# A change to a kernel

A Trainium2 kernel in Tile for eight cores. Each change is traced through the code before it is run; then its result is given, and at the end why.

## The inputs

From the reference program:

~~~python
D_MODEL = 2048
BATCH = 1
SEQ = 256
DEPTH = 2
N_MIXERS = 2
N_GLA = (DEPTH + N_MIXERS - 1) // N_MIXERS
N_NA = DEPTH // N_MIXERS
GRID_W = 64
GLA_HEADS = 4
GLA_DK = D_MODEL // 2
GLA_DV = D_MODEL
GLA_DK_HEAD = GLA_DK // GLA_HEADS
GLA_DV_HEAD = GLA_DV // GLA_HEADS
GLA_GATE_RANK = 16
GLA_GATE_TEMP = 16.0
GLA_CHUNK = 64
NA_HEADS = 16
NA_HEAD_DIM = D_MODEL // NA_HEADS
NA_MAX_KR = 8
NA_KC = 16
NA_NCB = GRID_W // NA_KC
D_FF = 11 * D_MODEL // 4
CONV_W = 3
LN_EPS = 1e-5
RMS_EPS = 1e-6
NEG_INF = -1e9
DEEPNORM_ALPHA = (2.0 * DEPTH) ** 0.25
DEEPNORM_BETA = (8.0 * DEPTH) ** -0.25
kernel_name = "hybrid_gla_natten_convffn_deepnorm"
_drawn_inputs = setup_float32
def setup_float32(seed: int = 0) -> dict:
    key = jax.random.key(0)
    ks = jax.random.split(key, 17)
    f32 = jnp.float32
    def nrm(k, shape, s):
        return jax.random.normal(k, shape, f32) * s
    x = nrm(ks[0], (BATCH, SEQ, D_MODEL), 1.0)
    gla_cols = 2 * GLA_DK + 2 * GLA_DV + 2 * GLA_GATE_RANK
    col = jnp.arange(gla_cols)
    gla_scale = jnp.where((col >= 2 * GLA_DK) & (col < 2 * GLA_DK + GLA_DV), DEEPNORM_BETA, 1.0).astype(f32)
    gla_w_in = nrm(ks[1], (N_GLA, D_MODEL, gla_cols), D_MODEL ** -0.5) * gla_scale
    gla_w_gate_up = nrm(ks[2], (N_GLA, 2, GLA_GATE_RANK, GLA_DK), GLA_GATE_RANK ** -0.5)
    gla_b_gate = nrm(ks[3], (N_GLA, 2, GLA_DK), 0.01)
    gla_norm_g = 1.0 + nrm(ks[4], (N_GLA, GLA_DV_HEAD), 0.02)
    gla_w_out = nrm(ks[5], (N_GLA, GLA_DV, D_MODEL), GLA_DV ** -0.5 * DEEPNORM_BETA)
    na_col = jnp.arange(3 * D_MODEL)
    na_scale = jnp.where(na_col >= 2 * D_MODEL, DEEPNORM_BETA, 1.0).astype(f32)
    na_w_in = nrm(ks[6], (N_NA, D_MODEL, 3 * D_MODEL), D_MODEL ** -0.5) * na_scale
    na_rpb = nrm(ks[7], (N_NA, NA_HEADS, 2 * NA_MAX_KR - 1, 2 * NA_KC - 1), 0.05)
    na_w_out = nrm(ks[8], (N_NA, D_MODEL, D_MODEL), D_MODEL ** -0.5 * DEEPNORM_BETA)
    ffn_w_up = nrm(ks[9], (DEPTH, D_MODEL, 2 * D_FF), D_MODEL ** -0.5)
    ffn_conv_w = nrm(ks[10], (DEPTH, CONV_W, 2 * D_FF), CONV_W ** -0.5)
    ffn_conv_b = nrm(ks[11], (DEPTH, 2 * D_FF), 0.01)
    ffn_w_down = nrm(ks[12], (DEPTH, D_FF, D_MODEL), D_FF ** -0.5 * DEEPNORM_BETA)
    ln_mix_g = 1.0 + nrm(ks[13], (DEPTH, D_MODEL), 0.02)
    ln_mix_b = nrm(ks[14], (DEPTH, D_MODEL), 0.02)
    ln_ffn_g = 1.0 + nrm(ks[15], (DEPTH, D_MODEL), 0.02)
    ln_ffn_b = nrm(ks[16], (DEPTH, D_MODEL), 0.02)
    return {"x": x,
            "gla_w_in": gla_w_in, "gla_w_gate_up": gla_w_gate_up, "gla_b_gate": gla_b_gate,
            "gla_norm_g": gla_norm_g, "gla_w_out": gla_w_out,
            "na_w_in": na_w_in, "na_rpb": na_rpb, "na_w_out": na_w_out,
            "ffn_w_up": ffn_w_up, "ffn_conv_w": ffn_conv_w, "ffn_conv_b": ffn_conv_b, "ffn_w_down": ffn_w_down,
            "ln_mix_g": ln_mix_g, "ln_mix_b": ln_mix_b, "ln_ffn_g": ln_ffn_g, "ln_ffn_b": ln_ffn_b}
def setup_float32(seed=0):
    import zlib
    import numpy as np
    out = dict(_drawn_inputs(seed))
    spreads = {}
    factors = {'gla_b_gate': 8.0, 'gla_norm_g': 25.796, 'na_rpb': 34.051, 'ffn_conv_b': 8.0}
    for name, (base, spread) in spreads.items():
        noise = np.random.default_rng([zlib.crc32(name.encode()), seed]).standard_normal(out[name].shape)
        drawn = base * np.exp(spread * noise) if base else spread * noise
        out[name] = __import__('jax').numpy.asarray(drawn.astype(out[name].dtype))
    for name, factor in factors.items():
        out[name] = (out[name] * factor).astype(out[name].dtype)
    return out
def setup_inputs():
    return {k: jnp.asarray(v).astype(jnp.bfloat16) for k, v in setup_float32(0).items()}
~~~

## The kernel

This version passes the check below. Parts that the changes do not touch are left out, as marked.

~~~python
import numpy as np
import ml_dtypes
import concourse.bass as bass
import concourse.tile as tile
from concourse import mybir
from concourse.replica_groups import get_cc_xor_peer_info
BF = mybir.dt.bfloat16
F32 = mybir.dt.float32
A = mybir.AluOpType
AF = mybir.ActivationFunctionType
X = mybir.AxisListType.X
ET = mybir.EngineType
D = 2048
DFF = 5632
ALPHA = 4.0 ** 0.25
RING_A = 18
RING_B = 2
INFLIGHT = 512
GROUP = [list(range(8))]
def input_shard_spec():
    s8 = ("core_a", "core_b", "hbm")
    return {
        "gla_w_out": (None, None, s8),
        "na_w_out": (None, None, s8),
        "ffn_w_down": (None, None, s8),
        "na_rpb": (None, s8, None, None),
    }
# ... lines 28 to 45 left out
def kernel(tc, ins, outs):
# ... lines 47 to 49 left out
    pid = nc.sync.partition_id()
# ... lines 51 to 55 left out
    with es:
        cp = es.enter_context(tc.sbuf_pool(name="const", bufs=1))
# ... lines 58 to 61 left out
        gp = glast.enter_context(tc.sbuf_pool(name="gla", bufs=1))
# ... lines 63 to 65 left out
        def bank(shape=(128, 258), dt=F32):
            return pm.tile(list(shape), dt, tag="mm", name="mm")
        def aux(shape, dt=F32):
            return pa.tile(list(shape), dt, tag="aux", name="aux")
        def mm(o, l, r, start, stop):
            return pe.matmul(o, l, r, start=start, stop=stop)
# ... lines 72 to 75 left out
        RINGS = {"A": RING_A, "B": RING_B}
# ... lines 77 to 79 left out
        smalls = []
        gate = []
        def sync_dep(inst, on, why):
            tc.add_manual_dep(
                inst.ins, on.ins.name,
                mybir.DependencyInfo(mybir.DependencyClass.Sync, mybir.DependencyReason.DATA),
                reason=why)
        def throttled(inst, kb):
            ahead = 0
            for prev, w in reversed(recent):
                if ahead >= (768 if state["next"] in wide else state["inflight"]):
                    sync_dep(inst, prev, "load order")
                    break
                ahead += w
            while gate:
                sync_dep(inst, gate.pop(), "load hold")
            recent.append((inst, kb))
        def small(n=1):
            for _ in range(n):
                if smalls and state["next"] >= smalls[0][2]:
                    o_, i_, _ = smalls.pop(0)
                    sp.dma_start(out=o_, in_=i_)
        def pump(upto=None):
            if upto is not None:
                state["limit"] = order[upto] + 1 if upto in order else len(loads)
            while state["next"] < min(len(loads), state["limit"]):
                nm, ring, parts = loads[state["next"]]
                used = sum(1 for j in range(state["prefix"], state["next"]) if ring_of[j] == ring)
                if ring is not None and used >= RINGS[ring]:
                    break
                if ring is None:
                    t = slots[nm[:-1]]
                elif ring == "A":
                    t = wpa.tile([128, 2048], BF, tag="wa", name="wa")
                else:
                    t = wpb.tile([128, 8, 960], BF, tag="wb", name="wb")
                slots[nm] = t
                for dst, src in parts:
                    d_ = dst(t)
                    throttled(sp.dma_start(out=d_, in_=src), int(np.prod(d_.shape)) // 512)
                    if state["smalls"]:
                        small()
                state["next"] += 1
        def done(*names):
            for n in names:
                state["done"].add(order[n])
                if n + "x" in order:
                    state["done"].add(order[n + "x"])
            while state["prefix"] in state["done"]:
                state["prefix"] += 1
            pump()
        SPLIT = {"go0": 1, "go1": 1, "u0c0": 3}
        def add_load(nm, parts, ring="A"):
            n = SPLIT.get(nm, len(parts))
            order[nm] = len(loads)
            ring_of.append(ring)
            loads.append((nm, ring, parts[:n]))
            if parts[n:]:
                add_load(nm + "x", parts[n:], None)
        def v8(t):
            return t[:].rearrange("q (r c) -> q r c", r=8)
        def halves(s):
            return [((lambda h: (lambda t: v8(t)[:, 4 * h:4 * h + 4, :]))(h), s[:, 4 * h:4 * h + 4, :]) for h in range(2)]
        def blk256(nm, src_rows):
            for p in range(2):
                add_load(f"{nm}{p}", halves(src_rows(p)))
        def kview(w2d, c0, n):
            return w2d[:, bass.ds(c0, n)].rearrange("(r p q) c -> q p r c", r=8, p=2, q=128)
        gw = ins["gla_w_in"][0]
        hq = pid * 128
        for nm, c0 in (("gk", (pid // 2) * 256 + 1024), ("gq", (pid // 2) * 256)):
            v = kview(gw, c0, 256)[:, bass.ds(pid % 2, 1)].rearrange("q o r c -> q (o r) c")
            add_load(nm, halves(v))
        for nm, c0 in (("gv", pid * 256 + 2048), ("gg", pid * 256 + 4096)):
            v = kview(gw, c0, 256)
            blk256(nm, lambda p, v=v: v[:, p])
        vo = ins["gla_w_out"][0].rearrange("(r p q) c -> q p r c", r=8, p=2, q=128)
        blk256("go", lambda p, v=vo: v[:, p])
        def add_ffn(l):
            up = ins["ffn_w_up"][l]
            for p in range(2):
                for s, nm in ((0, "a"), (1, "b")):
                    add_load(f"u{l}{nm}{p}", halves(kview(up, pid * 704 + s * DFF, 256)[:, p]))
                parts = []
                for s in range(2):
                    for k in range(4):
                        v = kview(up, pid * 704 + s * DFF + 256, 448)[:, p]
                        parts.append(((lambda k, s: (lambda t: t[:, 2 * k:2 * k + 2, 512 * s:512 * s + 448]))(k, s), v[:, 2 * k:2 * k + 2, :]))
                add_load(f"u{l}c{p}", parts, "B")
            dn = ins["ffn_w_down"][l].rearrange("(r x) c -> r x c", r=8)
            for i in range(5):
                add_load(f"d{l}{i}", halves(dn[:, i * 128:i * 128 + 128, :].rearrange("r q c -> q r c")))
            add_load(f"d{l}5", [
                ((lambda j: (lambda t: t[:, 256 * j:256 * j + 256]))(j),
                 dn[:, 640 + 16 * j:656 + 16 * j, :]) for j in range(4)])
        bfc = cp.tile([128, bfc_np.shape[1]], BF, name="bfc")
        flipb = bfc[:, 0:128]
        mfb = bfc[:, 128:256]
        mbb = bfc[:, 256:384]
        validb = bfc[:, 384:448]
        bigb = bfc[:, 448:512]
        identt = cp.tile([128, 128], BF, name="identt")
        identb = identt[:]
        identf = cp.tile([128, 128], F32, name="identf")
        onesb = cp.tile([128, 2], BF, name="onesb")
        pexp = cp.tile([128, 2], F32, name="pexp")
        xtok = gp.tile([128, 2, 2048], BF, name="xtok")
        wlr = gp.tile([128, 16, 32], BF, name="wlr")
        gup = gp.tile([32, 2, 128], BF, name="gup")
        smr = gp.tile([18, 128], BF, name="smr")
        gbr = gp.tile([2, 128], BF, name="gbr")
        cvr = gp.tile([22, 4, 128], BF, name="cvr")
        lnr = gp.tile([128, 128], BF, name="lnr")
        ngc = gp.tile([128, 2], F32, name="ngc")
        fgrow = cp.tile([128, 256], BF, name="fgrow")
        fbrow = cp.tile([128, 256], BF, name="fbrow")
        biasr = [cp.tile([128, 384], BF, name=f"biasr{h}") for h in range(2)]
        dve.memset(gup[:], 0.0)
        dve.memset(onesb[:], 1.0)
        dve.memset(pexp[:], -0.5)
        warm = cp.tile([128, 2], F32, name="warm")
        def preload(f):
            act.activation(warm[:, 0:1], pexp[:, 0:1], f)
        preload(AF.Softplus)
        KH = [gp.tile([128, 1280], BF, name=f"KH{z}") for z in range(2)]
        smb = gp.tile([128, 256], F32, name="smb")
# ... lines 206 to 211 left out
        x2 = ins["x"][0]
        act.dma_start(out=identb, in_=idb_d[:, :])
        pida = nc.scalar.partition_id()
        for hh in range(2):
            for t in range(2):
                throttled(sp.dma_start(out=xtok[:, t, 1024 * hh:1024 * hh + 1024],
                                       in_=x2[128 * t:128 * t + 128, 1024 * hh:1024 * hh + 1024]), 256)
        sp.dma_start(out=wlr[:], in_=gw[:, 6144:6176].rearrange("(k q) c -> q k c", q=128))
        pump("gk")
        for z in range(2):
            sp.dma_start(out=gup[16 * z:16 * z + 16, z, :], in_=ins["gla_w_gate_up"][0, z, :, bass.ds(hq, 128)])
        sp.dma_start(out=gbr[:], in_=ins["gla_b_gate"][0, :, bass.ds(hq, 128)])
        pump("gq")
        state["inflight"] = INFLIGHT
        state["smalls"] = True
        smalls.append((bfc[:], bfc_d[:, :], 0))
        psm = [(smr[16:18, :], ins["gla_norm_g"][0:1, bass.ds((pidp % 2) * 256, 256)].rearrange("l (d q) -> (l d) q", q=128))]
        for i, nm in enumerate(("ln_mix_g", "ln_mix_b", "ln_ffn_g", "ln_ffn_b")):
            psm.append((smr[4 * i:4 * i + 4, :], ins[nm][:, bass.ds(pidp * 256, 256)].rearrange("l (d q) -> l d q", q=128)))
        for i, nm in enumerate(("ln_mix_g", "ln_mix_b", "ln_ffn_g", "ln_ffn_b")):
            smalls.append((lnr[32 * i:32 * i + 32, :], ins[nm].rearrange("l (c q) -> (l c) q", q=128), 0))
        for l in range(2):
            w, b = ins["ffn_conv_w"][l], ins["ffn_conv_b"][l:l + 1]
            for j0, jn, src in ((0, 3, w), (3, 1, b)):
                for s in range(2):
                    smalls.append((cvr[11 * l + 5 * s:11 * l + 5 * s + 5, j0:j0 + jn, :],
                                   src[:, bass.ds(pid * 704 + s * DFF, 640)].rearrange("j (t q) -> t j q", q=128), 0))
                    smalls.append((cvr[11 * l + 10:11 * l + 11, j0:j0 + jn, 64 * s:64 * s + 64],
                                   src[:, bass.ds(pid * 704 + s * DFF + 640, 64)].unsqueeze(0), 0))
        for o_, i_ in psm:
            pool_e.dma_start(out=o_, in_=i_)
        rp = ins["na_rpb"][0]
        for hd in range(2):
            for hf in range(2):
                smalls.append((biasr[hd][64 * hf:64 * hf + 64, :].rearrange("q (j c) -> q j c", j=6),
                               bass.AP(tensor=rp.tensor, offset=hd * 465 + (5 - hf) * 31 - 48, ap=[[1, 64], [31, 6], [1, 64]]), 16))
        smalls.append((fgrow[:], ins["ln_ffn_g"][1:2, bass.ds(pid * 256, 256)].to_broadcast([128, 256]), 20))
        smalls.append((fbrow[:], ins["ln_ffn_b"][1:2, bass.ds(pid * 256, 256)].to_broadcast([128, 256]), 20))
        add_ffn(0)
        wide = range(order["u0c1"], order["d01"])
        nw = ins["na_w_in"][0]
        for nm, c0 in (("nq", pid * 256), ("nk", pid * 256 + 2048), ("nv", pid * 256 + 4096)):
            v = kview(nw, c0, 256)
            blk256(nm, lambda p, v=v: v[:, p])
        vo1 = ins["na_w_out"][0].rearrange("(r p q) c -> q p r c", r=8, p=2, q=128)
        blk256("no", lambda p, v=vo1: v[:, p])
        add_ffn(1)
        pump("go0")
        def wv(nm):
            return v8(slots[nm])
        OG = [wk.tile([128, 8, 256], BF, name=f"OG{p}") for p in range(2)]
        YB = [[cp.tile([128, 8, 272], BF, name=f"Y{s}{p}") for p in range(2)] for s in range(2)]
        YB.append(YB[0])
        STG = [cp.tile([128, 8, 4], F32, name=f"STG{i}") for i in range(3)]
        SSX = cp.tile([128, 2], F32, name="SSX")
        hbuf = [cp.tile([128, 260], BF, name=f"hb{i}") for i in range(4)]
        junk = wk.tile([128, 256], F32, name="junk")
        prm = cp.tile([128, 128], F32, name="prm")
        prma = cp.tile([128, 16], F32, name="prma")
        lnp = cp.tile([128, 128], BF, name="lnp")
        xo = [cp.tile([128, 2, 256], F32, name=f"xo{i}") for i in range(2)]
        xga = cp.tile([128, 2, 256], F32, name="xga")
        y32 = cp.tile([128, 2, 256], F32, name="y32")
        yg = [wk.tile([128, 256], BF, name=f"yg{p}") for p in range(2)]
        ybq = [wk.tile([128, 2, 256], BF, name=f"ybq{p}") for p in range(2)]
        RB = cp.tile([128, 2, 256], F32, name="RB")
        stp = [wk.tile([128, 4], F32, name=f"stp{i}") for i in range(2)]
        es2 = ExitStack()
        def open_coll(n, shared):
            c = es2.enter_context(tc.collective(replica_groups=GROUP, shared_outs=[s[:] for s in shared], sems=n))
            return {"cc": c, "sems": list(c.sems)}
        def bcast(C, dst, src, pattern="R p f -> S p R f", acq=None, sizes=None):
            sem = C["sems"].pop(0)
            inc = C["cc"].remote_dma_broadcast_einops(dst, src, remote_sem=sem, repeat=pattern, **({"sizes": sizes} if sizes else {}))
            inst = C["cc"].last_trigger
            C["cc"].wait_inc(sem, inc, acquire=[dst if acq is None else acq])
            return inst
        def pair_send(C, items):
            sems = [C["sems"].pop(0) for _ in items]
            for arm in tc.SwitchCoreId([ET.Pool]):
                peer = get_cc_xor_peer_info(arm.logical, 1, node_id_4=arm.node_id_4)
                for (dst, src), sem in zip(items, sems):
                    C["cc"].remote_dma(dst, src, remote_sem=sem, pid=peer.peer_pid, routing_id=peer.peer_routing_id,
                                       dma_engine_mask=peer.peer_dma_mask)
            for (dst, src), sem in zip(items, sems):
                C["cc"].wait_inc(sem, 16, acquire=[dst])
        for h in hbuf:
            pool_e.memset(h[:], 0.0)
        ATX = [gp.tile([128, 256], BF, name=f"ATX{i}") for i in range(2)]
        XR = [gp.tile([128, 1, 256], F32, name=f"XR{o}") for o in range(2)]
        C = open_coll(11, [XR[0], XR[1], SSX, OG[0], OG[1], YB[0][0], YB[0][1], STG[0]] + ATX)
        warmb = cp.tile([128, 256], BF, name="warmb")
        dve.memset(warmb[:], 0.0)
        pidv = nc.vector.partition_id()
        def warm_pe(n, ps=None):
            ps = bank((128, 256)) if ps is None else ps
            for _ in range(n):
                mm(ps[:], warmb[:, 0:128], warmb[:], True, True)
        warm_pe(6)
        pool_e.tensor_copy(identf[:], identb)
        xT = gp.tile([128, 2, 8, 256], BF, name="xT")
        for rr in range(2):
            for p in range(2):
                ps = bank((128, 4, 256), BF)
                for r4 in range(4):
                    r = rr * 4 + r4
                    for t in range(2):
                        pe.transpose(ps[:, r4, 128 * t:128 * t + 128], xtok[:, t, r * 256 + p * 128:r * 256 + p * 128 + 128], identb)
                if p == 0:
                    act.activation(xT[:, p, 4 * rr:4 * rr + 4, :], ps[:], AF.Copy)
                else:
                    dve.tensor_copy(xT[:, p, 4 * rr:4 * rr + 4, :], ps[:])
        lrps = bank((32, 256))
# ... lines 325 to 330 left out
        lrT = gp.tile([32, 256], BF, name="lrT")
        dve.tensor_copy(lrT[:], lrps[:])
        tps = aux((128, 2), BF)
        pe.transpose(tps[:], gbr[:], identb[0:2, 0:2])
        bg = gp.tile([128, 2], F32, name="bg")
        dve.tensor_scalar(out=bg[:], in0=tps[:], scalar1=-1.0, scalar2=0.0, op0=A.mult, op1=A.add)
        sps = gp.tile([128, 2, 256], F32, name="sps")
        ps = bank((128, 2, 256))
        for z in range(2):
            mm(ps[:, z, :], gup[:, z, :], lrT[:], True, True)
        for z in range(2):
            act.activation(sps[:, z, :], ps[:, z, :], AF.Softplus, bias=bg[:, z:z + 1], scale=-1.0)
        preload(AF.Exp)
        XS = [gp.tile([128, 1, 256], F32, name=f"XS{o}") for o in range(2)]
        qkps = [None, None]
        def xsend(o):
            act.activation(XS[o][:], qkps[o][:, bass.ds(1 - pida % 2, 1), :], AF.Copy)
            pair_send(C, [(XR[o][:], XS[o][:])])
        for o, nm in ((1, "gk"), (0, "gq")):
            qkps[o] = bank((128, 2, 256))
            for c in range(2):
                for r in range(8):
                    mm(qkps[o][:, c:c + 1, :], wv(nm)[:, r, 128 * c:128 * c + 128], xT[:, bass.ds(part, 1), r, :], r == 0, r == 7)
            if o == 1:
                xsend(o)
        done("gk", "gq")
        cum = gp.tile([128, 2, 256], F32, name="cum")
        for z in range(2):
            dve.tensor_tensor_scan(out=cum[:, z, :], data0=smb[:], data1=sps[:, z, :], initial=0.0, op0=A.mult, op1=A.add)
        EP = gp.tile([128, 2, 256], F32, name="EP")
        EM = gp.tile([128, 2, 256], F32, name="EM")
        dl = gp.tile([128, 2, 4], F32, name="dl")
        def exps(z):
            act.activation(EP[:, z, :], cum[:, z, :], AF.Exp, scale=-1.0 / 16.0)
            act.activation(EM[:, z, :], cum[:, z, :], AF.Exp, scale=1.0 / 16.0)
            e = 63 if z == 0 else 0
            act.activation(dl[:, z, :].unsqueeze(2), cum[:, z, :].rearrange("p (n s) -> p n s", s=64)[:, :, e:e + 1],
                           AF.Exp, scale=-1.0 / 16.0)
        exps(0)
        c4 = cum[:, 1, :].rearrange("p (n s) -> p n s", s=64)
        s4 = sps[:, 1, :].rearrange("p (n s) -> p n s", s=64)
        tot = gp.tile([128, 4, 1], F32, name="tot")
        dve.tensor_copy(tot[:], c4[:, :, 63:64])
        dve.tensor_tensor(out=s4, in0=s4, in1=c4, op=A.subtract)
        dve.tensor_tensor(out=c4, in0=s4, in1=tot[:].to_broadcast([128, 4, 64]), op=A.add)
        exps(1)
        xsend(0)
        QD = [gp.tile([128, 256], BF, name=f"QD{z}") for z in range(2)]
        def khv(z, c, lo, hi):
            return KH[z][:, 256 * c + lo:256 * c + hi]
        qk = [gp.tile([128, 1, 256], F32, name=f"qk{o}") for o in range(2)]
        def whole(o):
            dve.tensor_tensor(out=qk[o][:], in0=qkps[o][:, bass.ds(pidv % 2, 1), :], in1=XR[o][:], op=A.add)
        whole(1)
        for z in (1, 0):
# ... lines 386 to 388 left out
            for c in range(1, 4):
                if z == 0:
                    dve.tensor_scalar(out=khv(0, c, 0, 64 * c), in0=khv(0, c - 1, 0, 64 * c),
                                      scalar1=dl[:, 0, c - 1:c], scalar2=None, op0=A.mult)
                else:
                    cb = 3 - c
                    lo = 64 * (cb + 1)
                    act.activation(khv(1, cb, lo, 256), khv(1, cb + 1, lo, 256), AF.Copy, scale=dl[:, 1, cb + 1:cb + 2])
        whole(0)
        for z in range(2):
            dve.scalar_tensor_tensor(out=QD[z][:], in0=qk[0][:, 0, :], scalar=1.0 / 16.0, in1=EP[:, z, :], op0=A.mult, op1=A.mult)
        vtok = gp.tile([128, 2, 256], BF, name="vtok")
        def tokproj(nm, ps, p, ts=(0, 1)):
            for t in ts:
                for r in range(8):
                    mm(ps[t][:], xT[:, p, r, 128 * t:128 * t + 128], wv(f"{nm}{p}")[:, r, :], p + r == 0, p + r == 8)
        vps = [bank((128, 256)) for _ in range(2)]
        tokproj("gv", vps, 0)
        SF = bank((128, 2, 256))
        SB = bank((128, 2, 256))
        for z, S in ((0, SF), (1, SB)):
            for st in range(2):
                for c in range(4):
                    if (z == 0 and st == 1 and c < 2) or (z == 1 and st == 0 and c >= 2):
                        continue
                    mm(S[:, st, 64 * c:64 * c + 64], khv(z, c, 128 * st, 128 * st + 128), QD[z][:, 64 * c:64 * c + 64], True, True)
        ATP = gp.tile([128, 2, 256], BF, name="ATP")
        tmpF = gp.tile([128, 2, 128], F32, name="tmpF")
        tmpB = gp.tile([128, 2, 128], F32, name="tmpB")
        act.activation(ATP[:, 0, 128:256], SF[:, 0, 128:256], AF.Copy)
        act.activation(ATP[:, 1, 0:128], SB[:, 1, 0:128], AF.Copy)
        for st in range(2):
            sl = slice(128 * st, 128 * st + 128)
            dve.tensor_tensor(out=tmpF[:, st, :], in0=SF[:, st, sl], in1=mfb, op=A.mult)
        for st in range(2):
            sl = slice(128 * st, 128 * st + 128)
            dve.tensor_tensor(out=tmpB[:, st, :], in0=SB[:, st, sl], in1=mbb, op=A.mult)
        for st in range(2):
            sl = slice(128 * st, 128 * st + 128)
            last = dve.tensor_tensor(out=ATP[:, st, sl], in0=tmpF[:, st, :], in1=tmpB[:, st, :], op=A.add)
        pair_send(C, [(ATX[st][:], ATP[:, st, :]) for st in range(2)])
        gate.append(last)
        pump("go1")
        t1 = aux((128, 18), BF)
        pe.transpose(t1[:], smr[0:18, :], identb[0:18, 0:18])
        tokproj("gv", vps, 1)
        done("gv0", "gv1")
        for t in range(2):
            act.activation(vtok[:, t, :], vps[t][:], AF.Copy)
        act.activation(ngc[:], t1[:, 16:18], AF.Copy)
        act.activation(prm[:, 0:16], t1[:, 0:16], AF.Copy)
        act.activation(prma[:, 0:16], t1[:, 0:16], AF.Copy, scale=ALPHA)
        gps = [bank((128, 256)) for _ in range(2)]
        def gproj(p, o, rs=range(8)):
            for r in rs:
                mm(gps[o][:], wv(f"gg{p}")[:, r, 128 * o:128 * o + 128], xT[:, p, r, :], p + r == 0, p + r == 8)
        gproj(0, 0, range(4))
        AT = gp.tile([128, 2, 256], BF, name="AT")
        for st in range(2):
            dve.tensor_tensor(out=AT[:, st, :], in0=ATX[st][:], in1=ATP[:, st, :], op=A.add)
        OP = [bank((128, 256)) for _ in range(2)]
        ssl = gp.tile([128, 2], F32, name="ssl")
        sq = gp.tile([128, 2, 256], BF, name="sq")
        for o in range(2):
            for st in range(2):
                mm(OP[o][:], vtok[:, st, 128 * o:128 * o + 128], AT[:, st, :], st == 0, st == 1)
            act.activation(sq[:, o, :], OP[o][:], AF.Square)
        gproj(0, 0, range(4, 8))
        ssp = aux((128, 2))
        for t in range(2):
            for o in range(2):
                mm(ssp[:, t:t + 1], sq[:, o, 128 * t:128 * t + 128], onesb[:, 0:1], o == 0, o == 1)
        last = dve.tensor_copy(ssl[:], ssp[:])
        pair_send(C, [(SSX[:], ssl[:])])
        gate.append(last)
        pump("u0a0")
        gproj(1, 0)
        gproj(0, 1)
        gproj(1, 1)
        done("gg0", "gg1")
        sv = gp.tile([128, 2], F32, name="sv")
        rr_ = gp.tile([128, 2], F32, name="rr_")
        gt = gp.tile([128, 2, 256], F32, name="gt")
        gn = gp.tile([128, 2, 256], F32, name="gn")
        ogT = gp.tile([128, 2, 256], BF, name="ogT")
        dve.tensor_tensor(out=sv[:], in0=SSX[:], in1=ssl[:], op=A.add)
        dve.tensor_scalar(out=sv[:], in0=sv[:], scalar1=4.0 / 512.0, scalar2=4e-6, op0=A.mult, op1=A.add)
        pool_e.tensor_tensor(out=rr_[:], in0=sv[:], in1=pexp[:], op=A.pow)
        warm_pe(2)
        rrp = aux((128, 2, 128))
        for t in range(2):
            mm(rrp[:, t, :], rr_[:, t:t + 1].to_broadcast([128, 128]), identf[:], True, True)
        warm_pe(6)
        for o in range(2):
            act.activation(gt[:, o, :], gps[o][:], AF.Tanh, scale=0.5)
            dve.scalar_tensor_tensor(out=gn[:, o, :], in0=gt[:, o, :], scalar=1.0, in1=gps[o][:], op0=A.add, op1=A.mult)
            dve.scalar_tensor_tensor(out=gt[:, o, :], in0=OP[o][:], scalar=ngc[:, o:o + 1], in1=gn[:, o, :], op0=A.mult, op1=A.mult)
            last = dve.tensor_tensor(out=ogT[:, o, :], in0=gt[:, o, :], in1=rrp[:].rearrange("p a b -> p (a b)"), op=A.mult)
            bcast(C, OG[o][:], ogT[:, o, :])
        gate.append(last)
        pump("u0c0")
        def gb_cols(s, kind, l):
            for p in range(2):
                for gb in range(2):
                    c0 = (kind + gb) * 32 + l * 16 + p
                    act.activation(YB[s][p][:, :, 256 + gb:257 + gb], lnp[:, c0:c0 + 15:2].unsqueeze(2), AF.Copy)
        t2 = aux((128, 128), BF)
        pe.transpose(t2[:], lnr[:], identb)
        act.activation(lnp[:], t2[:], AF.Copy)
        def xga_init(src, gcol):
            for p in range(2):
                act.activation(xga[:, p, :], src[:, p, :], AF.Copy, scale=prma[:, gcol + p:gcol + p + 1])
        for p in range(2):
            act.activation(xo[0][:, p, :].unsqueeze(1), xT[:, p, bass.ds(pida, 1), :], AF.Copy)
        xga_init(xo[0], 0)
        gb_cols(0, 0, 0)
        gb_cols(1, 2, 0)
        def y_first(ps, s, Cc, gcol, xin):
            held = dve.scalar_tensor_tensor(out=yg[0][:], in0=ps, scalar=prm[:, gcol:gcol + 1], in1=xga[:, 0, :], op0=A.mult, op1=A.add)
            bcast(Cc, YB[s][0][:, :, 0:256], yg[0][:], acq=YB[s][0][:])
            gate.append(held)
            dve.scalar_tensor_tensor(out=y32[:, 0, :], in0=xin[:, 0, :], scalar=ALPHA, in1=ps, op0=A.mult, op1=A.add)
            act.activation(ybq[0][:, 1, :], y32[:, 0, :], AF.Square)
            dve.tensor_copy(ybq[0][:, 0, :], y32[:, 0, :])
        def stats_mm(p):
            ps = aux((128, 4))
            for k in range(2):
                for t in range(2):
                    mm(ps[:, 2 * k + t:2 * k + t + 1], ybq[p][:, k, 128 * t:128 * t + 128], onesb[:, 0:1], True, True)
            return ps
        def y_second(ps, s, Cc, gcol, xin, fill=None, warm=False):
            dve.scalar_tensor_tensor(out=y32[:, 1, :], in0=xin[:, 1, :], scalar=ALPHA, in1=ps, op0=A.mult, op1=A.add)
            act.activation(ybq[1][:, 1, :], y32[:, 1, :], AF.Square)
            dve.tensor_copy(ybq[1][:, 0, :], y32[:, 1, :])
            if fill is not None:
                fill()
            if warm:
                wb_ = bank((128, 256))
                warm_pe(3, wb_)
            s0 = stats_mm(0)
            if warm:
# ... lines 530 to 537 left out
            bcast(Cc, YB[s][1][:, :, 0:256], yg[1][:], acq=YB[s][1][:])
            gate.append(held)
        sm = {n_: wk.tile([128, 4], F32, name=f"sm_{n_}") for n_ in ("sum", "v", "r")}
        def stats_math(s_):
            s = sm["sum"]
            dve.tensor_reduce(out=s[:], in_=STG[s_][:].rearrange("p r f -> p f r"), axis=X, op=A.add)
            dve.scalar_tensor_tensor(out=sm["v"][:, 0:2], in0=s[:, 0:2], scalar=-1.0 / (D * D), in1=s[:, 0:2], op0=A.mult, op1=A.mult)
            dve.scalar_tensor_tensor(out=sm["v"][:, 2:4], in0=s[:, 2:4], scalar=1.0 / D, in1=sm["v"][:, 0:2], op0=A.mult, op1=A.add)
            dve.tensor_scalar(out=sm["v"][:, 0:2], in0=sm["v"][:, 2:4], scalar1=1e-5, scalar2=None, op0=A.add)
            pool_e.tensor_tensor(out=sm["r"][:, 0:2], in0=sm["v"][:, 0:2], in1=pexp[:], op=A.pow)
            dve.scalar_tensor_tensor(out=sm["r"][:, 2:4], in0=s[:, 0:2], scalar=-1.0 / D, in1=sm["r"][:, 0:2], op0=A.mult, op1=A.mult)
        def stats_bcast():
            ps = aux((128, 4, 128))
            for k in range(4):
                mm(ps[:, k, :], sm["r"][:, k:k + 1].to_broadcast([128, 128]), identf[:], True, True)
            act.activation(RB[:, 0, :], ps[:, 0:2, :].rearrange("p a b -> p (a b)"), AF.Copy)
            dve.tensor_copy(RB[:, 1, :], ps[:, 2:4, :].rearrange("p a b -> p (a b)"))
        def x_pieces():
            res = []
            for p in range(2):
                for k, op in ((0, A.mult), (1, A.add)):
                    res.append((lambda p, k, op: (lambda: pool_e.tensor_tensor(
                        out=y32[:, p, :], in0=y32[:, p, :], in1=RB[:, k, :], op=op)))(p, k, op))
            return res
        def x_finish(dst, gcol, nextg):
            for p in range(2):
                act.activation(dst[:, p, :], y32[:, p, :], AF.Identity, scale=prm[:, gcol + p:gcol + p + 1], bias=prm[:, gcol + 4 + p:gcol + 5 + p])
            if nextg is not None:
                xga_init(dst, nextg)
        def mixer_mm(ps, wname, p, o):
            for r in range(8):
                mm(ps[o][:], wv(f"{wname}{p}")[:, r, 128 * o:128 * o + 128], OG[p][:, r, :], p + r == 0, p + r == 8)
        def mixer_out(Cc, wname, s, gcol, xin, then):
            ps = [bank((128, 256)) for _ in range(2)]
            warm_pe(6, ps[0])
            mixer_mm(ps, wname, 0, 0)
            mixer_mm(ps, wname, 0, 1)
            mixer_mm(ps, wname, 1, 0)
            y_first(ps[0][:], s, Cc, gcol, xin)
            mixer_mm(ps, wname, 1, 1)
            y_second(ps[1][:], s, Cc, gcol, xin, warm=True)
            done(f"{wname}0", f"{wname}1")
            pump(then)
        mixer_out(C, "go", 0, 0, xo[0], "u1c0")
        t3 = aux((128, 4, 22), BF)
        for j in range(4):
            pe.transpose(t3[:, j, :], cvr[:, j, :], identb[0:22, 0:22])
        act.activation(prm[:, 16:104], t3[:].rearrange("p a b -> p (a b)"), AF.Copy)
        es2.close()
        glast.close()
        lp = es.enter_context(tc.sbuf_pool(name="late", bufs=1, reuse_waits="tile"))
        GB = [lp.tile([128, 8, 256], BF, name=f"G{i}") for i in range(5)]
        GB.append(lp.tile([128, 4, 256], BF, name="G5"))
        gT = [lp.tile([128, 256], BF, name=f"gT{i}") for i in range(6)]
        def ep_coeffs(ps, scale=None):
            gb = lp.tile([128, 2], F32, tag="gb", name="gb", bufs=4)
            if scale is None:
                dve.tensor_copy(gb[:], ps[:, 256:258])
            else:
                dve.tensor_scalar(out=gb[:], in0=ps[:, 256:258], scalar1=scale, scalar2=None, op0=A.mult)
            c0 = lp.tile([128, 256], BF, tag="c0", name="c0", bufs=4)
            pool_e.tensor_scalar(out=c0[:], in0=RB[:, 1, :], scalar1=gb[:, 0:1], scalar2=gb[:, 1:2], op0=A.mult, op1=A.add)
            return c0
        hcount = [0]
        def tile_a(ps, col):
            c0 = ep_coeffs(ps)
            u = lp.tile([128, 256], BF, tag="u", name="u", bufs=3)
            dve.tensor_tensor(out=u[:], in0=ps[:, 0:256], in1=RB[:, 0, :], op=A.mult)
            return c0, u, col
        def tile_b(st):
            c0, u, col = st
            h = hbuf[hcount[0] % 4]
            hcount[0] += 1
            dve.tensor_tensor(out=h[:, 2:258], in0=u[:], in1=c0[:], op=A.add)
            v1 = lp.tile([128, 256], BF, tag="v1", name="v1", bufs=3)
            act.activation(v1[:], h[:, 2:258], AF.Identity, scale=prm[:, col + 22:col + 23], bias=prm[:, col + 66:col + 67])
            v0 = lp.tile([128, 256], BF, tag="v0", name="v0", bufs=3)
            act.activation(v0[:], h[:, 1:257], AF.Copy, scale=prm[:, col:col + 1])
            return h, v1, v0, col
        def tile_c(st):
            h, v1, v0, col = st
            v2 = lp.tile([128, 256], BF, tag="v2", name="v2", bufs=3)
            dve.scalar_tensor_tensor(out=v2[:], in0=h[:, 3:259], scalar=prm[:, col + 44:col + 45], in1=v1[:], op0=A.mult, op1=A.add)
            return v2, v0
        def tile_d(st):
            v2, v0 = st
            v3 = lp.tile([128, 256], BF, tag="v3", name="v3", bufs=4)
            dve.tensor_tensor(out=v3[:], in0=v2[:], in1=v0[:], op=A.add)
            return v3
        def ffn_up(l, s, Cc, xdst, gprev, gnext, when=3):
            base = 16 + 11 * l
            def wtile(t, p, r):
                if t < 4:
                    return wv(f"u{l}{'ab'[t % 2]}{p}")[:, r, 128 * (t // 2):128 * (t // 2) + 128]
                c = slots[f"u{l}c{p}"]
                if t < 10:
                    i = t // 2 - 2
                    o = 512 * (t % 2) + 128 * i
                    return c[:, r, o:o + 128]
                return c[:, r, 384:512]
            def col(t):
                return base + (10 if t == 10 else (t % 2) * 5 + t // 2)
            preload(AF.Gelu)
            ps = [bank() for _ in range(6)]
            for t in range(6):
                for r in range(8):
                    mm(ps[t][:], wtile(t, 0, r), YB[s][0][:, r, 0:258], r == 0, False)
                if t == 0:
                    stats_math(s)
                if t == when:
                    stats_bcast()
            va = {}
            def finish(t, st):
                v3 = tile_d(st)
                if t == 10:
                    ga = lp.tile([64, 256], BF, tag="ga", name="ga", bufs=2)
                    act.activation(ga[:], v3[0:64, :], AF.Gelu)
                    dve.tensor_tensor(out=gT[5][0:64, :], in0=ga[:], in1=v3[64:128, :], op=A.mult)
                    for j in range(4):
                        bcast(Cc, GB[5][:, j, :], gT[5][16 * j:16 * j + 16, :], "R p f -> S (R p) f")
                elif t % 2 == 0:
                    ga = lp.tile([128, 256], BF, tag="ga2", name="ga2", bufs=2)
                    act.activation(ga[:], v3[:], AF.Gelu)
                    va[t] = ga
                else:
                    i = t // 2
                    dve.tensor_tensor(out=gT[i][:], in0=va[t - 1][:], in1=v3[:], op=A.mult)
                    bcast(Cc, GB[i][:], gT[i][:])
            pend = None
            xu = x_pieces()
            for t in range(11):
                if t < 6:
                    pst = ps[t]
                    for r in range(8):
                        mm(pst[:], wtile(t, 1, r), YB[s][1][:, r, 0:258], False, r == 7)
                else:
                    pst = bank()
                    for p in range(2):
                        for r in range(8):
                            mm(pst[:], wtile(t, p, r), YB[s][p][:, r, 0:258], p + r == 0, p + r == 8)
                if t == 3:
                    done(f"u{l}a0", f"u{l}b0", f"u{l}a1", f"u{l}b1")
                if t == 10:
                    finish(pend[0], tile_c(pend[1]))
                    pend = None
                st = tile_a(pst, col(t))
                if t > 5 and xu:
                    xu.pop(0)()
                if t in (3, 4):
# ... lines 687 to 697 left out
        DOWN = [(0, 0), (1, 0), (2, 0), (3, 0), (0, 1), (1, 1), (4, 0), (5, 0), (2, 1), (3, 1), (4, 1), (5, 1)]
        DOWN_LAST = [(0, 0), (1, 0), (2, 0), (3, 0), (0, 1), (4, 0), (5, 0), (1, 1), (2, 1), (3, 1), (4, 1), (5, 1)]
        def open_ffn(extra):
            return open_coll(9 + 6, GB + extra)
        es2 = ExitStack()
        with es2:
            C = open_ffn([YB[1][0], YB[1][1], STG[1]])
# ... lines 705 to 717 left out
            def p0mm(i):
                for r in range(8):
                    mm(ps6[i][:], wv(f"{names[i]}0")[:, r, 128 * (i % 2):128 * (i % 2) + 128], YB[1][0][:, r, 0:258], r == 0, False)
# ... lines 721 to 723 left out
        with es2:
            C = open_coll(5, [OG[0], OG[1], YB[2][0], YB[2][1], STG[2]])
            preload(AF.Exp)
            qkv = [lp.tile([128, 256], BF, name=f"qkv{i}") for i in range(6)]
# ... lines 728 to 730 left out
            prb = lp.tile([128, 2, 2, 256], BF, name="prb")
            pT = lp.tile([128, 2, 2, 256], BF, name="pT")
            vt = lp.tile([128, 2, 2, 128], BF, name="vt")
            oT = lp.tile([128, 2, 256], BF, name="oT")
            def p1mm(i):
                for r in range(8):
                    mm(ps6[i][:], wv(f"{names[i]}1")[:, r, 128 * (i % 2):128 * (i % 2) + 128], YB[1][1][:, r, 0:258], False, r == 7)
            ep = {}
            def epi_a(i):
                sc = 128.0 ** -0.5 if i < 2 else None
                c0 = ep_coeffs(ps6[i], sc)
                u = lp.tile([128, 256], BF, tag="u", name="u", bufs=3)
                dve.scalar_tensor_tensor(out=u[:], in0=ps6[i][:, 0:256], scalar=sc or 1.0, in1=RB[:, 0, :], op0=A.mult, op1=A.mult)
                ep[i] = (u, c0)
            def epi_b(i):
                u, c0 = ep[i]
                dve.tensor_tensor(out=qkv[i][:], in0=u[:], in1=c0[:], op=A.add)
            def scores(hd):
                res = []
                for t in range(2):
                    sc_ = bank((128, 256))
                    mm(sc_[:], flipb, biasr[hd][:, 128 - 128 * t:384 - 128 * t], True, False)
                    mm(sc_[:], qkv[hd][:, 128 * t:128 * t + 128], qkv[2 + hd][:], False, True)
                    res.append(sc_)
                return res
            def sm_max(hd, res):
                st = []
                for t in range(2):
                    nmx = lp.tile([128, 1], F32, tag="nmx", name="nmx", bufs=4)
                    dve.tensor_reduce(out=nmx[:], in_=res[t][:], axis=X, op=A.max, negate=True)
                    rs = lp.tile([128, 1], F32, tag="rs", name="rs", bufs=4)
                    ex = lp.tile([128, 256], BF, tag="ex", name="ex", bufs=4)
                    act.activation(ex[:], res[t][:], AF.Exp, bias=nmx[:], accum_out=rs[:])
                    st.append((rs, ex))
                return st
            def sm_recip(st):
                for rs, ex in st:
                    dve.reciprocal(rs[:], rs[:])
            def sm_scale(hd, t, st):
                rs, ex = st[t]
                dve.tensor_scalar(out=prb[:, hd, t, :], in0=ex[:], scalar1=rs[:], scalar2=None, op0=A.mult)
            def vtrans(hd):
                psv = aux((128, 256), BF)
                for kt in range(2):
                    pe.transpose(psv[:, 128 * kt:128 * kt + 128], qkv[4 + hd][:, 128 * kt:128 * kt + 128], identb)
                act.activation(vt[:, hd].rearrange("p a b -> p (a b)"), psv[:], AF.Copy)
            def probsT(hd):
                pst = aux((128, 2, 256), BF)
                for t in range(2):
                    for kt in range(2):
                        pe.transpose(pst[:, kt, 128 * t:128 * t + 128], prb[:, hd, t, 128 * kt:128 * kt + 128], identb)
                return pst
            def probs_copy(hd, pst):
                dve.tensor_copy(pT[:, hd], pst[:])
            def attend(hd, n):
                po = bank((128, 256))
                warm_pe(n, po)
                for kt in range(2):
                    mm(po[:], vt[:, hd, kt, :], pT[:, hd, kt, :], kt == 0, kt == 1)
                last = act.activation(oT[:, hd, :], po[:], AF.Copy)
                bcast(C, OG[hd][:], oT[:, hd, :])
                if hd == 1:
                    gate.append(last)
                    pump("u1b1")
# ... lines 795 to 837 left out
        ST2 = [cp.tile([128, 8, 6], F32, name=f"ST2{t}") for t in range(2)]
        OB = OG
        es2 = ExitStack()
        with es2:
            C = open_coll(9 + 7, GB + ST2 + OB)
            ffn_up(1, 2, C, xo[1], 2, None)
            xab = lp.tile([128, 2, 256], BF, name="xab")
# ... lines 845 to 847 left out
            def tail_stats(t):
                s6 = lp.tile([128, 6], F32, name=f"s6{t}")
                dve.bn_stats(out=s6[:], in_=ps[t][:])
                bcast(C, ST2[t][:], s6[:])
            def tail_out(t):
                q = lp.tile([128, 8], F32, name=f"fin{t}")
                yc = lp.tile([128, 256], F32, name=f"yc{t}")
# ... lines 855 to 859 left out
                ob = lp.tile([128, 256], BF, name=f"ob{t}")
# ... lines 861 to 881 left out
~~~

## The check

Each version is built for the chip and then run in the instruction-level simulator with its race detector on. The run must end, and the outputs must be finite and agree with the reference within bounds. A version can fail by a data race, a semaphore race, a deadlock, NaN or inf, wrong values, a read of memory that it has not written, or a refusal by the build. The simulator fills memory that was never written with NaN and refuses most reads of bytes that still belong to an earlier tile. Tile gives a tile its slot at its first write; tiles of one tag take their slots in the order in which the code first writes them, while other ready work may be reordered; a deadlock over slots is found when the kernel is built. The race detector takes semaphore waits and drains, with what follows from them, as order. Queue order serves between TensorE's matmuls and transposes, except in the row-tile case below; on another engine it does not order a compute instruction's write after an earlier compute instruction's read, whatever the distance. It also counts as data races, when nothing orders them, two engines on one PSUM bank and 32-partition quadrant, reads included; two matmuls from different row tiles of one tiling mode into one bank and quadrant; and two Pool instructions in which different Q7 cores both read or both write the same 16 partitions, the cores being counted from each operand's start partition. A wait on an engine's compute instruction covers its earlier compute instructions. Most reads of SBUF or PSUM bytes last written under another tensor's name are refused, padding included.

## Change 1, to the kernel above

~~~diff
--- before.py
+++ after.py
@@ -128,7 +128,7 @@
             while state["prefix"] in state["done"]:
                 state["prefix"] += 1
             pump()
-        SPLIT = {"go0": 1, "go1": 1, "u0c0": 3}
+        SPLIT = {"gg0": 1, "gg1": 1, "go0": 1, "go1": 1, "u0c0": 3}
         def add_load(nm, parts, ring="A"):
             n = SPLIT.get(nm, len(parts))
             order[nm] = len(loads)
@@ -188,7 +188,7 @@
         gup = gp.tile([32, 2, 128], BF, name="gup")
         smr = gp.tile([18, 128], BF, name="smr")
         gbr = gp.tile([2, 128], BF, name="gbr")
-        cvr = gp.tile([22, 4, 128], BF, name="cvr")
+        cvr = cp.tile([22, 4, 128], BF, name="cvr")
         lnr = gp.tile([128, 128], BF, name="lnr")
         ngc = gp.tile([128, 2], F32, name="ngc")
         fgrow = cp.tile([128, 256], BF, name="fgrow")
@@ -233,11 +233,12 @@
         for l in range(2):
             w, b = ins["ffn_conv_w"][l], ins["ffn_conv_b"][l:l + 1]
             for j0, jn, src in ((0, 3, w), (3, 1, b)):
-                for s in range(2):
-                    smalls.append((cvr[11 * l + 5 * s:11 * l + 5 * s + 5, j0:j0 + jn, :],
-                                   src[:, bass.ds(pid * 704 + s * DFF, 640)].rearrange("j (t q) -> t j q", q=128), 0))
-                    smalls.append((cvr[11 * l + 10:11 * l + 11, j0:j0 + jn, 64 * s:64 * s + 64],
-                                   src[:, bass.ds(pid * 704 + s * DFF + 640, 64)].unsqueeze(0), 0))
+                halfs = src.rearrange("j (s f) -> s j f", s=2)
+                for k in range(2):
+                    smalls.append((cvr[11 * l + 5 * k:11 * l + 5 * k + 5, j0:j0 + jn, :],
+                                   halfs[k, :, bass.ds(pid * 704, 640)].rearrange("j (t q) -> t j q", q=128), 0))
+                smalls.append((cvr[11 * l + 10:11 * l + 11, j0:j0 + jn, :].rearrange("o j (s q) -> o s j q", s=2),
+                               halfs[:, :, bass.ds(pid * 704 + 640, 64)].unsqueeze(0), 0))
         for o_, i_ in psm:
             pool_e.dma_start(out=o_, in_=i_)
         rp = ins["na_rpb"][0]
@@ -256,7 +257,7 @@
         vo1 = ins["na_w_out"][0].rearrange("(r p q) c -> q p r c", r=8, p=2, q=128)
         blk256("no", lambda p, v=vo1: v[:, p])
         add_ffn(1)
-        pump("go0")
+        pump("gg0")
         def wv(nm):
             return v8(slots[nm])
         OG = [wk.tile([128, 8, 256], BF, name=f"OG{p}") for p in range(2)]
@@ -344,8 +345,10 @@
         XS = [gp.tile([128, 1, 256], F32, name=f"XS{o}") for o in range(2)]
         qkps = [None, None]
         def xsend(o):
-            act.activation(XS[o][:], qkps[o][:, bass.ds(1 - pida % 2, 1), :], AF.Copy)
+            last = act.activation(XS[o][:], qkps[o][:, bass.ds(1 - pida % 2, 1), :], AF.Copy)
             pair_send(C, [(XR[o][:], XS[o][:])])
+            gate.append(last)
+            pump("gg1" if o else "go0")
         for o, nm in ((1, "gk"), (0, "gq")):
             qkps[o] = bank((128, 2, 256))
             for c in range(2):
@@ -413,20 +416,14 @@
                         continue
                     mm(S[:, st, 64 * c:64 * c + 64], khv(z, c, 128 * st, 128 * st + 128), QD[z][:, 64 * c:64 * c + 64], True, True)
         ATP = gp.tile([128, 2, 256], BF, name="ATP")
-        tmpF = gp.tile([128, 2, 128], F32, name="tmpF")
-        tmpB = gp.tile([128, 2, 128], F32, name="tmpB")
-        act.activation(ATP[:, 0, 128:256], SF[:, 0, 128:256], AF.Copy)
-        act.activation(ATP[:, 1, 0:128], SB[:, 1, 0:128], AF.Copy)
+        act.activation(ATP[:, 0, :], SF[:, 0, :], AF.Copy)
+        act.activation(ATP[:, 1, 128:256], SF[:, 1, 128:256], AF.Copy)
         for st in range(2):
             sl = slice(128 * st, 128 * st + 128)
-            dve.tensor_tensor(out=tmpF[:, st, :], in0=SF[:, st, sl], in1=mfb, op=A.mult)
-        for st in range(2):
-            sl = slice(128 * st, 128 * st + 128)
-            dve.tensor_tensor(out=tmpB[:, st, :], in0=SB[:, st, sl], in1=mbb, op=A.mult)
-        for st in range(2):
-            sl = slice(128 * st, 128 * st + 128)
-            last = dve.tensor_tensor(out=ATP[:, st, sl], in0=tmpF[:, st, :], in1=tmpB[:, st, :], op=A.add)
+            last = dve.copy_predicated(ATP[:, st, sl], mbb, SB[:, st, sl])
+        act.activation(ATP[:, 1, 0:128], SB[:, 1, 0:128], AF.Copy)
         pair_send(C, [(ATX[st][:], ATP[:, st, :]) for st in range(2)])
+        small(99)
         gate.append(last)
         pump("go1")
         t1 = aux((128, 18), BF)
@@ -464,8 +461,7 @@
         pump("u0a0")
         gproj(1, 0)
         gproj(0, 1)
-        gproj(1, 1)
-        done("gg0", "gg1")
+        gproj(1, 1, range(4))
         sv = gp.tile([128, 2], F32, name="sv")
         rr_ = gp.tile([128, 2], F32, name="rr_")
         gt = gp.tile([128, 2, 256], F32, name="gt")
@@ -474,11 +470,12 @@
         dve.tensor_tensor(out=sv[:], in0=SSX[:], in1=ssl[:], op=A.add)
         dve.tensor_scalar(out=sv[:], in0=sv[:], scalar1=4.0 / 512.0, scalar2=4e-6, op0=A.mult, op1=A.add)
         pool_e.tensor_tensor(out=rr_[:], in0=sv[:], in1=pexp[:], op=A.pow)
-        warm_pe(2)
         rrp = aux((128, 2, 128))
         for t in range(2):
             mm(rrp[:, t, :], rr_[:, t:t + 1].to_broadcast([128, 128]), identf[:], True, True)
+        gproj(1, 1, range(4, 8))
         warm_pe(6)
+        done("gg0", "gg1")
         for o in range(2):
             act.activation(gt[:, o, :], gps[o][:], AF.Tanh, scale=0.5)
             dve.scalar_tensor_tensor(out=gn[:, o, :], in0=gt[:, o, :], scalar=1.0, in1=gps[o][:], op0=A.add, op1=A.mult)
@@ -579,10 +576,6 @@
             done(f"{wname}0", f"{wname}1")
             pump(then)
         mixer_out(C, "go", 0, 0, xo[0], "u1c0")
-        t3 = aux((128, 4, 22), BF)
-        for j in range(4):
-            pe.transpose(t3[:, j, :], cvr[:, j, :], identb[0:22, 0:22])
-        act.activation(prm[:, 16:104], t3[:].rearrange("p a b -> p (a b)"), AF.Copy)
         es2.close()
         glast.close()
         lp = es.enter_context(tc.sbuf_pool(name="late", bufs=1, reuse_waits="tile"))
@@ -646,6 +639,11 @@
                     stats_math(s)
                 if t == when:
                     stats_bcast()
+                if l == 0 and t == 4:
+                    t3 = aux((128, 4, 22), BF)
+                    for j in range(4):
+                        pe.transpose(t3[:, j, :], cvr[:, j, :], identb[0:22, 0:22])
+                    act.activation(prm[:, 16:104], t3[:].rearrange("p a b -> p (a b)"), AF.Copy)
             va = {}
             def finish(t, st):
                 v3 = tile_d(st)
~~~

### Trace

1. The hunks, in order.
 - `SPLIT` gains gg0 and gg1, which adds loads "gg0x" and "gg1x" with ring None.
 - `cvr` moves from pool `gp` to `cp`, 1 KiB per partition.
 - The conv loads become three DMAs per (l, w/b) instead of four.
 - `pump("go0")` becomes `pump("gg0")`.
 - `xsend` gates loads on its ACT copy and pumps "gg1" or "go0".
 - `tmpF`, `tmpB` and their mask products give way to ACT copies plus `copy_predicated` with mask `mbb`. `small(99)` follows.
 - `gproj(1, 1)` is cut in two around the `rrp` matmuls, `warm_pe(2)` goes, and `done("gg0", "gg1")` moves later.
 - `t3` (tag aux) moves from after the mixer into `ffn_up`, at l == 0 and t == 4.

2. Split loads. The order is now gk 0, gq 1, gv0 2, gv1 3, gg0 4, gg0x 5, gg1 6, gg1x 7, go0 8, go0x 9, go1 10, go1x 11, u0a0 12. Is "gg0x" written into the right tile? `t = slots[nm[:-1]]` gives slots["gg0"], set one trip earlier. `done` also marks `n + "x"`, so `prefix` can pass index 5. Ring None is not counted against the 18 of ring A.

3. Is every load emitted before its reader? `pump("gg0")` issues 2, 3 and 4. `xsend(1)` pumps 5 and 6, and `xsend(0)` pumps 7 and 8. `gproj(0, 0)` reads gg0 after both calls in program order, and `gproj(1, ·)` reads gg1 later still. After the scores, `pump("go1")` issues 9 and 10, and `pump("u0a0")` issues 11 and 12, before `mixer_out`. The order holds.

4. Can the new gates form a cycle? Load 5 waits for the ACT copy into `XS[1]`, which needs gk, xT and identb, all issued earlier. Load 7 waits for the copy into `XS[0]`. That copy sits on ACT behind `exps(1)`, which needs cum, sps, gbr, gup and wlr; these loads are also issued before any gate. The gq load is index 1. Neither ACT copy waits for a remote write. No cycle appears.

5. Does `bfc` still arrive? It is the first entry of `smalls`, with threshold 0. The part counts under `pump("gg0")` are 2 + 2 + 1 = 5, so bfc and the four lnr rows go out before any gate. The four parts of 5 to 8 pop four cvr entries. There are 2 × 2 × 3 = 12 cvr entries, so 8 remain. `small(99)` runs with next = 9, pops those 8, then meets biasr with threshold 16 and pops nothing more. The biasr and fgrow entries go out with later parts, as indices 16 and 20 are passed.

6. Conv addresses. `src` is [3, 11264] or [1, 11264]; `halfs` is [2, jn, 5632]. `halfs[k, :, ds(pid*704, 640)]` starts at k·5632 + pid·704, the old column, and becomes [5, jn, 128], the destination's shape. The tail destination [1, jn, 128] becomes [1, 2, jn, 64], and its source [2, jn, 64] with unsqueeze is [1, 2, jn, 64]. Element (s, j, q) lands at column 64s + q, as before. The SBUF side steps only within a row. With jn = 3 there are three dims above size 1, as many as the wide loads of the passing code have, and the innermost run is 64 contiguous elements. Rows 0 to 21 are all covered.

7. Score assembly. Which columns of SF and SB hold data? SF skips st = 1 with c < 2, so SF[:, 1, 0:128] is unwritten; SB[:, 0, 128:256] is unwritten. The new reads are SF[:, 0, 0:256], SF[:, 1, 128:256], SB[:, 0, 0:128], SB[:, 1, 128:256] and SB[:, 1, 0:128]. None touches an unwritten part, and together they fill all of ATP.

8. Overlap. ACT writes ATP[:, 0, 0:128] and DVE then overwrites a predicate's share of it; Tile orders the pair across engines. SF and SB are 2 × 256 × 4 = 2048 bytes, one bank each. ACT's final SB read and DVE's SB reads share a bank, and Tile serializes two engines on one bank. The `copy_predicated` has one PSUM input, SB, and one SBUF input, so the limit of one PSUM tensor input that the Trainium skill gives under PSUM holds. Partitions all start at 0.

9. Is the selection equal to the old sum? Old: SF·mfb + SB·mbb. New: SB where mbb is nonzero, otherwise SF. The two agree if both masks are 0/1 and complementary. If both held the diagonal, one of its two terms would be lost. The masks come from `_consts`, which is left out, so this stays open; SF is also kept unmasked where mbb is zero, which is right under the same complement. The rounding differs little, since one of the old terms is then zero.

10. The mask dtype. `mbb` is a BF view; 1.0 has nonzero bits, so truth by value or by bit pattern selects alike. The Trainium skill's VectorE page names `CopyPredicated` only for a start-partition check, which is met, and does not say that a mask must be an integer. This too stays open.

11. `gproj(1, 1)`: start comes with p + r == 0 in `gproj(0, 1)`; stop with p + r == 8, at p = 1, r = 7, now in the second piece. The `rrp` matmuls between the pieces write another bank, so their clearing of written bits misses gps[1]. `gt` reads gps[1] only after the second piece. One warm bank fewer is taken from tag mm. `done` follows the last reader of gg1.

12. `t3`. At t = 4 the aux tile of `stats_bcast` (t = 3) precedes it if `when` is 3, and its ACT and DVE readers do not depend on t3. `prm[:, 16:104]` is written in the first loop; the first reader is `tile_b` in the second. For l = 1 the same columns remain. Each transpose is 22 × 2 = 44 bytes, a multiple of 4 and even in count, so pairs form aligned words. `cvr` in `cp` survives `glast.close()`, which matters because the read now comes after it. `cp` grows 1 KiB, while `gp` loses 1 KiB with cvr and 2 KiB with tmpF and tmpB; a total cannot be formed.

13. Weighing. Loads, gates, conv addresses, accumulation groups and the moved transpose all close. The riskiest new access is `copy_predicated(ATP[:, st, sl], mbb, SB[:, st, sl])`. Its memory use closes through the written ranges of step 7 and the bank order of step 8, while its values rest on unseen masks and its dtype on no stated rule. Should it fail, wrong values through a shared diagonal or a build refusal are the likeliest forms. Nothing printed shows either, so the forecast is a pass with moderate confidence.

Verdict before the run: it passes the check (chance of passing: 64 in 100).

### Result

The version was refused by the build.

~~~text
AssertionError: copy_predicated: mask has dtype dt.bfloat16, which must be a 1-, 2- or 4-byte integer dtype (int8, uint8, int16, uint16, int32 or uint32); the engine tests the mask's raw bits, so pass a same-size integer bitcast of a float mask, e.g. mask.bitcast(dt.uint32) (the compiler back end: "Expect argument datatype to be of type" followed by those six)
~~~

## Trying a fix

Step 10 left this open: it took the bfloat16 view `mbb` to serve as a mask because 1.0 has nonzero bits. The message names that operand of `copy_predicated`: `dt.bfloat16` is refused and a 1-, 2- or 4-byte integer is required. A same-size `bitcast` to uint16 supplies that and keeps the raw bits.

~~~diff
--- before.py
+++ after.py
@@ -421,5 +421,5 @@
         for st in range(2):
             sl = slice(128 * st, 128 * st + 128)
-            last = dve.copy_predicated(ATP[:, st, sl], mbb, SB[:, st, sl])
+            last = dve.copy_predicated(ATP[:, st, sl], mbb.bitcast(mybir.dt.uint16), SB[:, st, sl])
         act.activation(ATP[:, 1, 0:128], SB[:, 1, 0:128], AF.Copy)
         pair_send(C, [(ATX[st][:], ATP[:, st, :]) for st in range(2)])
~~~

The mask becomes uint16 of the same size and shape, so the assertion's demand is met, and 1.0 keeps nonzero bits while 0.0 stays zero. Two risks remain: the build may object to an fp32 PSUM source with a bfloat16 destination, and the masks, built in left-out lines, may overlap on the diagonal or hold other values than 0 and 1, giving wrong values. Neither is shown by a printed line, so a pass is somewhat likelier than not. Chance of passing: 66 in 100.

The patched version was refused by the build.

~~~text
ValueError: Unable to balance aps with more than 3 dims for APs cvr_129 and ffn_conv_w with shapes [1, 2, 3, 64] and [2, 3, 1, 64]; aps [[512, 1], [64, 2], [128, 3], [1, 64]] and [[5632, 2], [11264, 3], [1, 1], [1, 64]]
Generated at kernel.py:101
ant_traceback:   File "test.py", line 543, in test_kernel
_ret = kernel(tc, ins, outs)
File "kernel.py", line 380, in kernel
xsend(0)
File "kernel.py", line 351, in xsend
pump("gg1" if o else "go0")
File "kernel.py", line 121, in pump
small()
File "kernel.py", line 101, in small
sp.dma_start(out=o_, in_=i_)
[cut]
~~~

### A second try, on top of the first

The first fault is gone: the assertion on `copy_predicated` no longer shows, and another fault that it hid does. `pump("go0")` in `xsend(0)` issues the tail entry as `cvr_129` against `ffn_conv_w`. Its destination has four dims, [512, 1], [64, 2], [128, 3], [1, 64]: row, half, tap, column. The source steps 5632 between halves and 11264 between taps, so neither side folds, and more than 3 dims is refused. Step 6 counted only dims above size 1. The changed line that takes both halves at once, `"o j (s q) -> o s j q"`, sets it off. A repair can drop the half dim: one DMA per half, [1, jn, 64] on both sides, inside the loop over `k`. The bias tail comes from the same line and is split alike. The two 640-column entries have three dims and stay. The message is cut after its last frame.

~~~diff
--- before.py
+++ after.py
@@ -238,6 +238,6 @@
                     smalls.append((cvr[11 * l + 5 * k:11 * l + 5 * k + 5, j0:j0 + jn, :],
                                    halfs[k, :, bass.ds(pid * 704, 640)].rearrange("j (t q) -> t j q", q=128), 0))
-                smalls.append((cvr[11 * l + 10:11 * l + 11, j0:j0 + jn, :].rearrange("o j (s q) -> o s j q", s=2),
-                               halfs[:, :, bass.ds(pid * 704 + 640, 64)].unsqueeze(0), 0))
+                    smalls.append((cvr[11 * l + 10:11 * l + 11, j0:j0 + jn, 64 * k:64 * k + 64],
+                                   halfs[k, :, bass.ds(pid * 704 + 640, 64)].unsqueeze(0), 0))
         for o_, i_ in psm:
             pool_e.dma_start(out=o_, in_=i_)
~~~

Each tail now has dims 1, jn and 64, the form that the passing kernel used, and fills columns 64k to 64k + 63 of the same row. The conv entries grow from 12 to 16; four leave with loads 5 to 8, and `small(99)` issues the other 12 before `t3` reads. What remains is the values from the unseen masks, the aux slots for the moved `t3`, and the detector, which has not run yet. A pass is likelier than not. Chance of passing: 73 in 100.

The patched version passed the check.

The last run confirms that both refusals are gone and that the simulator's check passes; the patched version was not run on a chip. Each patch cures its fault for the check. Given up is the merging of the conv tails: four DMAs per layer and source again, as before the change. The first forecast's doubt about the masks was a guess at left-out lines.

## Why change 1 failed

The first rule comes from the first message: a `copy_predicated` mask must have an integer dtype. Before the change `mbb` was an arithmetic factor, `in1=mbb, op=A.mult`, and a product accepts a bf16 operand.

The second rule comes from the second message: access patterns that still have more than 3 dims after folding cannot be balanced. Before the change each tail DMA wrote one half, so the half dim was absent.

On a chip. The build refuses this version, so no program exists and nothing reaches a chip.

The trace in hindsight. Step 10 reached the deciding operand ("`mbb` is a BF view") but left the dtype open, and step 13 forecast a pass although it named a build refusal among the likeliest failures. Step 10's argument from nonzero bits bears on the selected values, not on whether the builder takes the operand, so it gave no support for a pass. The warning signs were `BF` in the `bfc` tile, the bare slice `mbb = bfc[:, 256:384]`, and its move from a multiply to the mask position with no bitcast.

Step 6's element addresses hold, but its count did not settle whether the build takes the merged tail. It set "three dims above size 1" beside the wide loads. The wide loads have three dims with the partition dim included, while the tail destination `[1, 2, jn, 64]` has its one-row partition dim besides those three.

Step 9's open question, masks that might not be complementary, proved no fault for the check: the patched version makes the same selection with the same mask bits and passes. The load indices, the count of 12 conv entries with 8 left for `small(99)`, the 1 KiB for `cvr` and the 44-byte transposes recount correctly for the failing version.

To carry over. When a change replaces a multiply by a float mask with `copy_predicated`, check the dtype under which the mask is passed: it must be a 1-, 2- or 4-byte integer type, so a bf16 mask cannot be passed as it is, even where its bits would select correctly; a same-size integer bitcast keeps the bits and is accepted. When a change merges DMAs, count the dims of both sides that remain after folding, a partition dim of size 1 included where the build keeps it, as it did here; more than 3 that cannot be balanced are refused.
